# Scaling the GLA output early, two token tiles at a time through a small staging buffer with write-back to DRAM

A Trainium2 kernel in raw Bass, reviewed for correctness before it was run.

## The reference

~~~python
import math
import jax, jax.numpy as jnp
from jax import lax
import numpy as np
D_MODEL = 1024
BATCH = 1
SEQ = 1024
DEPTH = 2
A_HEADS = 8
A_HEAD_DIM = 64
A_WIDTH = A_HEADS * A_HEAD_DIM
IDX_HEADS = 8
IDX_DIM = 64
TOPK_MAX = 256
Q_BLOCK = 128
REL_BUCKETS = 32
REL_MAX_DIST = 128
B_HEADS = 4
B_KEY_DIM = 64
B_VAL_DIM = 128
B_KEY_WIDTH = B_HEADS * B_KEY_DIM
B_VAL_WIDTH = B_HEADS * B_VAL_DIM
GATE_RANK = 16
GATE_NORMALIZER = 16.0
GLA_CHUNK = 64
LRU_WIDTH = D_MODEL
LRU_BLOCKS = 4
LRU_BLOCK_DIM = LRU_WIDTH // LRU_BLOCKS
CONV_WIDTH = 4
LRU_C = 8.0
EPS = 1e-6
N_EVEN = (DEPTH + 1) // 2
N_ODD = DEPTH // 2
EVEN_SPLIT_SIZES = (
    A_WIDTH, A_WIDTH, A_WIDTH, A_WIDTH,
    IDX_HEADS * IDX_DIM, IDX_DIM, IDX_HEADS,
    B_KEY_WIDTH, B_KEY_WIDTH, B_VAL_WIDTH,
    B_VAL_WIDTH, GATE_RANK,
)
EVEN_IN = sum(EVEN_SPLIT_SIZES)
MIX_WIDTH_EVEN = A_WIDTH + B_VAL_WIDTH
kernel_name = "hybrid_dsa_gla_rglru_sandwich"
def split_points(sizes):
    pts, acc = [], 0
    for sz in sizes[:-1]:
        acc += sz
        pts.append(acc)
    return pts
def rmsnorm(x, w):
    xf = x.astype(jnp.float32)
    y = xf * lax.rsqrt(jnp.mean(xf * xf, axis=-1, keepdims=True) + EPS)
    return (y * w.astype(jnp.float32)).astype(x.dtype)
def t5_bucket(rel):
    n = jnp.maximum(rel, 0)
    max_exact = REL_BUCKETS // 2
    nf = jnp.maximum(n, 1).astype(jnp.float32)
    large = max_exact + (jnp.log(nf / max_exact) / math.log(REL_MAX_DIST / max_exact)
                         * (REL_BUCKETS - max_exact)).astype(jnp.int32)
    large = jnp.minimum(large, REL_BUCKETS - 1)
    return jnp.where(n < max_exact, n, large)
def dsa_attention(q, k, v, q_idx, k_idx, w_idx, rel_table):
    b, s, h, dh = q.shape
    topk = min(TOPK_MAX, s // 4)
    nblk = s // Q_BLOCK
    key_pos = jnp.arange(s)
    def to_blocks(t):
        return jnp.moveaxis(t.reshape(b, nblk, Q_BLOCK, *t.shape[2:]), 1, 0)
    def block_fn(args):
        qb, qib, wb, blk = args
        q_pos = blk * Q_BLOCK + jnp.arange(Q_BLOCK)
        causal = key_pos[None, :] <= q_pos[:, None]
        il = jnp.einsum('bthd,bsd->bths', qib, k_idx).astype(jnp.float32) * IDX_DIM ** -0.5
        score = jnp.einsum('bth,bths->bts', wb.astype(jnp.float32), jax.nn.relu(il))
        score = jnp.where(causal[None], score, -jnp.inf)
        _, idx = lax.top_k(score, topk)
        valid = idx <= q_pos[None, :, None]
        k_sel = jax.vmap(lambda kk, ii: kk[ii])(k, idx)
        v_sel = jax.vmap(lambda vv, ii: vv[ii])(v, idx)
        bias = rel_table[t5_bucket(q_pos[None, :, None] - idx)].astype(jnp.float32)
        logits = jnp.einsum('bthd,btkhd->bthk', qb, k_sel).astype(jnp.float32) * dh ** -0.5
        logits = logits + jnp.moveaxis(bias, -1, -2)
        logits = jnp.where(valid[:, :, None, :], logits, -jnp.inf)
        p = jax.nn.softmax(logits, axis=-1).astype(v.dtype)
        return jnp.einsum('bthk,btkhd->bthd', p, v_sel)
    outs = lax.map(block_fn, (to_blocks(q), to_blocks(q_idx), to_blocks(w_idx),
                              jnp.arange(nblk)))
    return jnp.moveaxis(outs, 0, 1).reshape(b, s, h, dh)
def gla_chunked(q, k, v, log_a):
    b, s, h, dk = q.shape
    dv = v.shape[-1]
    c = GLA_CHUNK
    n = s // c
    f32 = jnp.float32
    def chunk(t):
        return t.astype(f32).reshape(b, n, c, h, t.shape[-1])
    qc = chunk(q) * dk ** -0.5
    kc, vc, gc = chunk(k), chunk(v), chunk(log_a)
    G = jnp.cumsum(gc, axis=2)
    G_last = G[:, :, -1:]
    q_dec = qc * jnp.exp(G)
    k_dec = kc * jnp.exp(-G)
    k_tail = kc * jnp.exp(G_last - G)
    A = jnp.einsum('bnihd,bnjhd->bnhij', q_dec, k_dec)
    mask = jnp.tril(jnp.ones((c, c), dtype=bool))
    A = jnp.where(mask, A, 0.0)
    o_intra = jnp.einsum('bnhij,bnjhv->bnihv', A, vc)
    chunk_state = jnp.einsum('bnjhd,bnjhv->bnhdv', k_tail, vc)
    decay = jnp.exp(G_last[:, :, 0])
    def step(S, inp):
        d, u = inp
        return d[..., None] * S + u, S
    S0 = jnp.zeros((b, h, dk, dv), f32)
    _, S_prev = lax.scan(step, S0, (jnp.moveaxis(decay, 1, 0), jnp.moveaxis(chunk_state, 1, 0)))
    S_prev = jnp.moveaxis(S_prev, 0, 1)
    o_inter = jnp.einsum('bnihd,bnhdv->bnihv', q_dec, S_prev)
    return (o_intra + o_inter).reshape(b, s, h, dv)
def head_rmsnorm(o):
    of = o.astype(jnp.float32)
    return of * lax.rsqrt(jnp.mean(of * of, axis=-1, keepdims=True) + EPS)
def causal_dwconv(x, w, bias):
    s = x.shape[1]
    xp = jnp.pad(x, ((0, 0), (CONV_WIDTH - 1, 0), (0, 0)))
    y = xp[:, 0:s] * w[0]
    for j in range(1, CONV_WIDTH):
        y = y + xp[:, j:j + s] * w[j]
    return y + bias
def rglru(x, w_a, b_a, w_x, b_x, lam):
    b, s, w = x.shape
    xb = x.reshape(b, s, LRU_BLOCKS, LRU_BLOCK_DIM)
    r = jax.nn.sigmoid((jnp.einsum('bsnd,nde->bsne', xb, w_a).reshape(b, s, w) + b_a).astype(jnp.float32))
    i = jax.nn.sigmoid((jnp.einsum('bsnd,nde->bsne', xb, w_x).reshape(b, s, w) + b_x).astype(jnp.float32))
    log_a = -LRU_C * r * jax.nn.softplus(-lam.astype(jnp.float32))
    a = jnp.exp(log_a)
    mult = jnp.sqrt(-jnp.expm1(2.0 * log_a))
    u = mult * (i * x.astype(jnp.float32))
    def combine(e1, e2):
        a1, b1 = e1
        a2, b2 = e2
        return a1 * a2, a2 * b1 + b2
    _, hs = lax.associative_scan(combine, (a, u), axis=1)
    return hs.astype(x.dtype)
def setup_inputs(seed: int = 0) -> dict:
    key = jax.random.key(seed)
    ks = jax.random.split(key, 20)
    f32 = jnp.float32
    def nrm(k, shape, scale):
        return jax.random.normal(k, shape, f32) * scale
    u = jax.random.uniform(ks[16], (N_ODD, LRU_WIDTH), f32, 0.9, 0.999)
    a0 = u ** (1.0 / LRU_C)
    return {
        'x': nrm(ks[0], (BATCH, SEQ, D_MODEL), 1.0),
        'rel_bias': nrm(ks[1], (REL_BUCKETS, A_HEADS), 0.2),
        'pre_norm': 1.0 + nrm(ks[2], (DEPTH, D_MODEL), 0.05),
        'post_norm': 1.0 + nrm(ks[3], (DEPTH, D_MODEL), 0.05),
        'even_w_in': nrm(ks[4], (N_EVEN, D_MODEL, EVEN_IN), D_MODEL ** -0.5),
        'even_gate_w2': nrm(ks[5], (N_EVEN, GATE_RANK, B_KEY_WIDTH), GATE_RANK ** -0.5),
        'even_gate_b2': nrm(ks[6], (N_EVEN, B_KEY_WIDTH), 0.1),
        'even_w_out': nrm(ks[7], (N_EVEN, MIX_WIDTH_EVEN, D_MODEL), MIX_WIDTH_EVEN ** -0.5),
        'odd_w_in': nrm(ks[8], (N_ODD, D_MODEL, 2 * LRU_WIDTH), D_MODEL ** -0.5),
        'odd_conv_w': nrm(ks[9], (N_ODD, CONV_WIDTH, LRU_WIDTH), CONV_WIDTH ** -0.5),
        'odd_conv_b': nrm(ks[10], (N_ODD, LRU_WIDTH), 0.02),
        'odd_w_a': nrm(ks[11], (N_ODD, LRU_BLOCKS, LRU_BLOCK_DIM, LRU_BLOCK_DIM), LRU_BLOCK_DIM ** -0.5),
        'odd_b_a': nrm(ks[12], (N_ODD, LRU_WIDTH), 0.02),
        'odd_w_x': nrm(ks[13], (N_ODD, LRU_BLOCKS, LRU_BLOCK_DIM, LRU_BLOCK_DIM), LRU_BLOCK_DIM ** -0.5),
        'odd_b_x': nrm(ks[14], (N_ODD, LRU_WIDTH), 0.02),
        'odd_lambda': jnp.log(a0) - jnp.log1p(-a0),
        'odd_w_out': nrm(ks[15], (N_ODD, LRU_WIDTH, D_MODEL), LRU_WIDTH ** -0.5),
    }
def reference(x, rel_bias, pre_norm, post_norm, even_w_in, even_gate_w2, even_gate_b2,
              even_w_out, odd_w_in, odd_conv_w, odd_conv_b, odd_w_a, odd_b_a, odd_w_x,
              odd_b_x, odd_lambda, odd_w_out):
    b, s, _ = x.shape
    even_pts = split_points(EVEN_SPLIT_SIZES)
    for layer in range(DEPTH):
        h = rmsnorm(x, pre_norm[layer])
        if layer % 2 == 0:
            e = layer // 2
            proj = h @ even_w_in[e]
            (aq, ak, av, ag, iq, ik, iw, bq, bk, bv, bg, blr) = jnp.split(proj, even_pts, axis=-1)
            a_out = dsa_attention(
                aq.reshape(b, s, A_HEADS, A_HEAD_DIM),
                ak.reshape(b, s, A_HEADS, A_HEAD_DIM),
                av.reshape(b, s, A_HEADS, A_HEAD_DIM),
                iq.reshape(b, s, IDX_HEADS, IDX_DIM), ik,
                iw * IDX_HEADS ** -0.5, rel_bias)
            a_out = a_out.reshape(b, s, A_WIDTH) * jax.nn.silu(ag)
            gate_logit = (blr @ even_gate_w2[e] + even_gate_b2[e]).astype(jnp.float32)
            log_a = jax.nn.log_sigmoid(gate_logit) / GATE_NORMALIZER
            g_out = gla_chunked(
                bq.reshape(b, s, B_HEADS, B_KEY_DIM),
                bk.reshape(b, s, B_HEADS, B_KEY_DIM),
                bv.reshape(b, s, B_HEADS, B_VAL_DIM),
                log_a.reshape(b, s, B_HEADS, B_KEY_DIM))
            g_out = head_rmsnorm(g_out).reshape(b, s, B_VAL_WIDTH).astype(x.dtype) * jax.nn.silu(bg)
            mix = jnp.concatenate([a_out, g_out], axis=-1) @ even_w_out[e]
        else:
            o = layer // 2
            proj = h @ odd_w_in[o]
            xr, g = jnp.split(proj, [LRU_WIDTH], axis=-1)
            xr = causal_dwconv(xr, odd_conv_w[o], odd_conv_b[o])
            hr = rglru(xr, odd_w_a[o], odd_b_a[o], odd_w_x[o], odd_b_x[o], odd_lambda[o])
            mix = (hr * jax.nn.silu(g)) @ odd_w_out[o]
        x = x + rmsnorm(mix, post_norm[layer])
    return x
_drawn_inputs = setup_inputs
def setup_inputs(seed=0):
    import zlib
    import numpy as np
    out = dict(_drawn_inputs(seed))
    spreads = {}
    factors = {'rel_bias': 3.087, 'odd_b_a': 22.387, 'odd_b_x': 8.0}
    for name, (base, spread) in spreads.items():
        noise = np.random.default_rng([zlib.crc32(name.encode()), seed]).standard_normal(out[name].shape)
        drawn = base * np.exp(spread * noise) if base else spread * noise
        out[name] = __import__('jax').numpy.asarray(drawn.astype(out[name].dtype))
    for name, factor in factors.items():
        out[name] = (out[name] * factor).astype(out[name].dtype)
    return out
~~~

## The kernel before

This version passed the check below.

Parts that the change does not touch are left out, as marked.

~~~python
from contextlib import ExitStack, contextmanager
from itertools import zip_longest
import numpy as np
import concourse.bass as bass
from concourse import mybir
F32 = mybir.dt.float32
F32R = mybir.dt.float32r
BF16 = mybir.dt.bfloat16
I32 = mybir.dt.int32
ALU = mybir.AluOpType
ACT = mybir.ActivationFunctionType
P = 128
T = 1024
D = 1024
NT = T // P
KD = D // P
HALF = 512
A_HEADS, A_DIM = 8, 64
PAIRS = A_HEADS // 2
TOPK = 256
B_HEADS, B_KEY, B_VAL = 4, 64, 128
CHUNK = 64
NCH = T // CHUNK
RANK = 16
BUCKETS, MAX_DIST = 32, 128
NEAR = 2 * P
LRU_BLOCKS = 4
EPS = 1e-6
LRU_C = 8.0
NEG = -3.0e38
AQ, AK, AV, AG = 0, 512, 1024, 1536
IQ, IK, BQ, BV, BG, BLR = 2048, 2560, 2632, 3144, 3656, 4168
IW_BLR_AT = 96
QBS = list(range(TOPK // P, NT))
GROUPS = ([2, 5, 7], [3, 4, 6])
COL = {qb: n for n, qb in enumerate(GROUPS[0] + GROUPS[1])}
BITS = 31
LOGIT_SCALE = (A_DIM ** -0.5, 1.0)
# ... lines 39 to 56 left out
def build(nc, x, rel_bias, pre_norm, post_norm, even_w_in, even_gate_w2, gate_b2, even_w_out,
          odd_w_in, odd_channels, odd_w_a, odd_w_x, odd_w_out, near_buckets, out):
    ctx = ExitStack()
    KB = 1024
    BASE = 16512
# ... lines 62 to 65 left out
    def dram(name, shape):
        return nc.dram_tensor(name, shape, F32).ap()
    def sem(name):
        return ctx.enter_context(nc.semaphore(name))
# ... lines 70 to 102 left out
    score = at("score", [P, o1], F32, R3)
    low_mask = at("low_mask", [P, 3 * P], F32, R3 + o1 * 4)
    nearm = at("nearm", [P, NT, NEAR], BF16, R3 + (o1 + 3 * P) * 4)
    v = at("v", [P, NT, A_HEADS * A_DIM], F32, R3 + (o1 + 3 * P) * 4 + 4 * KB)
    def score_of(qb):
        return score[:, sc_off[qb]:sc_off[qb] + (qb + 1) * P]
    def mask_of(qb):
        return score_of(qb) if qb in QBS else low_mask[:, qb * P:(2 * qb + 1) * P]
    bqk = at("bqk", [P, 4, T], F32, R1)
    bv = at("bv", [P, NT, B_HEADS * B_VAL], F32, R1 + 16 * KB)
    gst = at("gst", [P, 2, HALF], F32, R1 + 40 * KB)
    g_sig = at("g_sig", [P, HALF], F32, R1 + 46 * KB)
    wq = at("wq", [P, NT, A_HEADS], F32, R1 + 62 * KB)
    SM = R1 + 62 * KB + 256
    cand = at("cand", [P, 6], I32, SM)
    rej = at("rej", [P, 6], I32, SM + 32)
    cnt = at("cnt", [P, 6], F32, SM + 64)
    need = at("need", [P, 6], F32, SM + 96)
    eqt = at("eqt", [P, T], BF16, R1 + 60 * KB)
    rank = at("rank", [P, T], F32, R1 + 56 * KB)
    junk1 = at("junk1", [P, 3, T], BF16, R1 + 56 * KB)
    kdec = at("kdec", [P, 2, T], F32, R1 + 48 * KB)
    g_a = at("g_a", [P, T], F32, R1 + 36 * KB)
    g_b = at("g_b", [P, T], F32, R1 + 44 * KB)
    g_n0 = at("g_n0", [P, T], F32, R1 + 44 * KB)
    g_n1 = at("g_n1", [P, T], F32, R1 + 40 * KB)
    g_c = at("g_c", [P, T], F32, R2 + 20 * KB)
    kn = at("kn", [P, 2, 2, P], F32, R1 + 44 * KB)
    g_d = at("g_d", [P, T], F32, R1 + 32 * KB)
    gjunk = at("gjunk", [P, B_HEADS, B_VAL], BF16, R2 + 19 * KB)
    reset = at("reset", [P, T], BF16, R2 + 16 * KB)
    tri = at("tri", [P, P], I32, R2 + 18 * KB)
    tri_f = at("tri_f", [P, P], F32, R2 + 18 * KB + 512)
    att = at("att", [P, 2, B_HEADS, P], F32, R2 + 32 * KB)
    state = at("state", [P, 4, 2, B_VAL], F32, R2 + 36 * KB)
    g_st = at("g_st", [P, 2, B_HEADS * B_VAL], F32, R1 + 32 * KB)
    qkH = [at("qkH0", [P, 2, T], F32R, R1 + 16 * KB), at("qkH1", [P, 2, T], F32R, R2 + 16 * KB)]
    qkL = [at("qkL0", [P, 2, T], F32R, R1 + 24 * KB), at("qkL1", [P, 2, T], F32R, R2 + 32 * KB)]
    prob = at("prob", [P, 4, T], F32, R1 + 36 * KB)
    pT = at("pT", [P, 2, HALF], F32, R1 + 32 * KB)
    near = at("near", [P, 4, NEAR], F32, R1 + 52 * KB)
    mixT = at("mixT", [P, KD, T], F32, R1)
    a_gate = at("a_gate", [P, T], F32, R1 + 56 * KB)
    rl_wide = at("rl_wide", [P, P], F32, R1 + 62 * KB + 512)
    rl = at("rl", [P, 2, 2, A_DIM], F32, R1 + 63 * KB)
    a_gate_0 = at("a_gate_0", [P, T], F32, R1 + 8 * KB)
    g_back = [at(f"g_back{i}", [P, NT // 2, B_HEADS * B_VAL], F32, R2 + off * KB) for i, off in enumerate((8, 24))]
    msH = at("msH", [P, 2, KD, P], F32R, R2 + 16 * KB)
    msL = at("msL", [P, 2, KD, P], F32R, R2 + 32 * KB)
    xt1 = at("xt1", [P, 2, D], F32, R3)
    tmp1 = at("tmp1", [P, 2, D], F32, R3 + 8 * KB)
    hn1 = at("hn1", [P, 2, D], F32, R3 + 16 * KB)
    junk2 = at("junk2", [P, D], BF16, R3 + 24 * KB)
    wpre1 = at("wpre1", [P, D], F32, R3 + 26 * KB)
    wpost = at("wpost", [P, D], F32, R3 + 33280)
    h1H = at("h1H", [P, KD, T], F32R, R1 + 16 * KB)
    h1L = [at("h1L0", [P, KD // 2, T], F32R, R1), at("h1L1", [P, KD // 2, T], F32R, R1 + 48 * KB)]
    w_slot_H = [at(f"w_slot_H{i}", [P, KD, P], F32R, R2 + off * KB) for i, off in enumerate((8, 12, 16))]
    w_slot_L = [at(f"w_slot_L{i}", [P, KD, P], F32R, R2 + off * KB) for i, off in enumerate((24, 28, 20))]
    xr = at("xr", [P, 2, T + 4], F32, R2 + 32 * KB)
    gw_raw = at("gw_raw", [P, 2, 2, 2 * P], F32, R3 + 1 * KB)
    gwH = at("gwH", [P, 2, 2, 2 * P], F32R, R3 + 5 * KB)
    gwL = at("gwL", [P, 2, 2, 2 * P], F32R, R3 + 9 * KB)
    t_r = at("t_r", [P, 2, T], F32, R3 + 13 * KB)
    t_i = at("t_i", [P, 2, T], F32, R3 + 21 * KB)
    t_a = at("t_a", [P, 2, T], F32, R3 + 29 * KB)
    silu_g = at("silu_g", [P, 2, T], F32, R0 + 56 * KB)
    ys_at = [R2 + 32 * KB, R2 + 36 * KB] + [R0 + (40 + 4 * i) * KB for i in range(4)] + [R0 + 32 * KB, R0 + 36 * KB]
    ysH = [at(f"ysH{k}", [P, T], F32R, ys_at[k]) for k in range(KD)]
    ysL = [at(f"ysL{k}", [P, T], F32R, R0 + 4 * k * KB) for k in range(KD)]
    w2_at = [(R3 + 5 * KB, R3 + 9 * KB), (R2 + 12 * KB, R2 + 28 * KB), (R2 + 16 * KB, R2 + 20 * KB)]
    w2_at += [(R1 + 8 * i * KB, R1 + (8 * i + 4) * KB) for i in range(KD - 3)]
    w2oH = [at(f"w2oH{k}", [P, D], F32R, w2_at[k][0]) for k in range(KD)]
    w2oL = [at(f"w2oL{k}", [P, D], F32R, w2_at[k][1]) for k in range(KD)]
    wpost2 = at("wpost2", [P, D], F32, R3 + 1 * KB)
    xt2 = at("xt2", [P, 2, D], F32, R0 + 56 * KB)
    tmp2 = at("tmp2", [P, 2, D], F32, R3 + 21 * KB)
    junk3 = at("junk3", [P, D], BF16, R3 + 29 * KB)
    ident = at("ident", [P, P], F32, R4)
    small = at("small", [P, 200], F32, R4 + 512)
    epst, onet = small[:, 0:1], small[:, 1:2]
    ssq, rms, rstd = small[:, 2:10], small[:, 10:18], small[:, 18:26]
    mx, nmx, lsum, inv = small[:, 176:180], small[:, 180:184], small[:, 30:34], small[:, 172:174]
    b2 = small[:, 34:36]
    decay = small[:, 36:68].rearrange("p (a c) -> p a c", a=2)
    gssq, grms, grstd = small[:, 68:100], small[:, 100:132], small[:, 132:164]
    odd_par = small[:, 68:132]
    conv_w = small[:, 68:100].rearrange("p (c j) -> p c j", j=4)
    conv_b, bias_a, bias_x = small[:, 100:108], small[:, 108:116], small[:, 116:124]
    lam, lam_e, lam_p, lam_n = (small[:, 124 + 8 * n:132 + 8 * n] for n in range(4))
    lam_z = small[:, 164:172]
    ps = ctx.enter_context(nc.psum_tensor("ps", [P, 8, HALF], F32))
    bias_d = dram("bias_d", [A_HEADS, P, 3 * P])
    gate_d = dram("gate_d", [KD, P, T])
    gla_d = dram("gla_d", [T, B_HEADS * B_VAL])
    x1_d = dram("x1_d", [T, D])
    w_even = even_w_in[0].rearrange("(k p) n -> p k n", p=P)
# ... lines 200 to 202 left out
    C_AV, C_BV, C_BQK, C_AG, C_BG, C_PAIR, C_WOE, C_ODD, C_WOO = 4, 8, 12, 16, 20, 24, 32, 40, 56
    BQK_ORDER = (0, 2, 1, 3)
    def dst_slot(c):
        return c % 4 if c < C_BQK else c % 2
    N_IQ = C_AV + 1
    FIRST = [(c, hf) for hf in range(2) for c in range(N_IQ)]
    PRODUCTS = [("first", q) for q in range(2 * N_IQ)] + [("iw",)]
# ... lines 210 to 215 left out
    BY_DVE = ("first", "iw", "pair")
# ... lines 217 to 226 left out
            i, n = divmod(c - C_AV, 4)
            return nth_product(("av", "bv")[i], n // 2, NT - 1)
        if c < C_AG:
            return nth_product("bqk", BQK_ORDER[c - C_BQK], 1)
        if c < C_PAIR:
            return nth_product("g", c, 1)
        return nth_product("pair", (c - C_PAIR) // 2, 2 + c % 2)
    def before_in_slot(c):
        return c - 4 if c < C_BQK else (c - 4 if c < C_BQK + 2 else c - 2)
    def gla_at(t):
        turned = 7 * t // 4 + 1
        return turned, turned + 1, min(turned + 3, 15)
    MASK_BESIDE = (29, 31, 34, 38, 42, 44, 48, 52)
    STATE_BESIDE = (31, 32, 36, 40, 44, 46, 50, 54)
    INDEXED = []
    for n in range(len(QBS) * PAIRS):
        INDEXED.append(("score", QBS[n // PAIRS], n % PAIRS))
        if n % 3 == 2:
            INDEXED.append(("av", 0, n // 3))
    small_in = sem("small_in")
    x_in = [sem(f"x_in{t}") for t in range(NT)]
    raw_in = [sem("raw_in0"), sem("raw_in1")]
    mixed_in, mixed_pad, mixed_hi, mixed_lo = sem("mixed_in"), sem("mixed_pad"), sem("mixed_hi"), sem("mixed_lo")
    w_hi, w_lo = sem("w_hi"), sem("w_lo")
    const_done = sem("const_done")
    rms_ready, h_ready, h_turned, hh_done, hl_done = (sem(n) for n in ("rms_ready", "h_ready", "h_turned", "hh_done", "hl_done"))
    proj_full, proj_high, proj_free = sem("proj_full"), sem("proj_high"), sem("proj_free")
    bias_sum, bias_row, bias_out = sem("bias_sum"), sem("bias_row"), sem("bias_out")
    ik_twice = sem("ik_twice")
    sc_full, relu_done, acc_done, diag_done = (sem(n) for n in ("sc_full", "relu_done", "acc_done", "diag_done"))
    mask_ready, mask_low, near_base = sem("mask_ready"), sem("mask_low"), sem("near_base")
    gate_out = [sem("gate_out0"), sem("gate_out1")]
    w2_in = sem("w2_in")
    gla_const, ln_ready, cum_ready, exp_ready, decs_ready = (sem(n) for n in ("gla_const", "ln_ready", "cum_ready", "exp_ready", "decs_ready"))
    kn_full, kn_ready, att_full, att_ready, u_full, st_ready, o_full, o_out, gla_norm, gla_scaled = (
        sem(n) for n in ("kn_full", "kn_ready", "att_full", "att_ready", "u_full", "st_ready", "o_full", "o_out", "gla_norm", "gla_scaled"))
    silu_done = sem("silu_done")
    gla_root, proj_copied = sem("gla_root"), sem("proj_copied")
    gla_out = [sem("gla_out0"), sem("gla_out1")]
    near_in = [sem(f"near_in{i}") for i in range(4)]
    near_ready = sem("near_ready")
    s_full, s_masked, max_ready, exp_done = ([sem(f"{n}{e}") for e in range(2)] for n in ("s_full", "s_masked", "max_ready", "exp_done"))
    turn_full, turn_out, pv_done, out_done = sem("turn_full"), sem("turn_out"), sem("pv_done"), sem("out_done")
    rl_ready, rl_full = sem("rl_ready"), sem("rl_full")
    a_gate_in, a_gate_0_in, a_gated = [sem("a_gate_in0"), sem("a_gate_in1")], sem("a_gate_0_in"), sem("a_gated")
    b_gate_in = [sem(f"b_gate_in{j}") for j in range(KD // 2)]
    g_back_in = [sem("g_back_in0"), sem("g_back_in1")]
    b_turned, b_gated = sem("b_turned"), sem("b_gated")
    ms_first = sem("ms_first")
    row_in, units_begun = sem("row_in"), sem("units_begun")
    ms_hi, ms_lo, mix_full, post_rms, post_done, x1_ready = (sem(n) for n in ("ms_hi", "ms_lo", "mix_full", "post_rms", "post_done", "x1_ready"))
    x1_in, x1_out = [sem("x1_in0"), sem("x1_in1")], [sem("x1_out0"), sem("x1_out1")]
    rms1_ready, h1_ready, h1_turned, h1h_done, h1l_done = (sem(n) for n in ("rms1_ready", "h1_ready", "h1_turned", "h1h_done", "h1l_done"))
    par_in, lam_1, lam_3 = sem("par_in"), sem("lam_1"), sem("lam_3")
    gw_in, gw_hi, gw_lo, gw_used = sem("gw_in"), sem("gw_hi"), sem("gw_lo"), sem("gw_used")
    xr_ready, conv_done, xch_done, xcl_done = sem("xr_ready"), sem("conv_done"), sem("xch_done"), sem("xcl_done")
    odd_full, xr_pad, sgg_done, silu_g_done = sem("odd_full"), sem("xr_pad"), sem("sgg_done"), sem("silu_g_done")
    input_gated, recurred = sem("input_gated"), sem("recurred")
    gate_full, gate_sig, decay_done, tanh_done, ratio_done, mult_done, y_done = (
        sem(n) for n in ("gate_full", "gate_sig", "decay_done", "tanh_done", "ratio_done", "mult_done", "y_done"))
    x2_in, o2_out = [sem("x2_in0"), sem("x2_in1")], [sem("o2_out0"), sem("o2_out1")]
    ys_hi, ys_lo, mix2_full, post2_rms, post2_done, x2_ready = (sem(n) for n in ("ys_hi", "ys_lo", "mix2_full", "post2_rms", "post2_done", "x2_ready"))
    dve_step, act_step, pool_step, pe_step = sem("dve_step"), sem("act_step"), sem("pool_step"), sem("pe_step")
    ODD_SEQ = [(0, 0), (0, 1), (1, 0), (1, 1), (0, 2), (0, 3), (2, 0), (2, 1),
               (1, 2), (1, 3), (3, 0), (3, 1), (2, 2), (2, 3), (3, 2), (3, 3)]
    ODD_HALVES = [(0, 0), (1, 0), (0, 1), (1, 1)] + [(i, hf) for i in range(2, len(ODD_SEQ)) for hf in range(2)]
    ODD_BANK = [0, 1, 6, 7]
    W2_BANK = [2, 4, 0, 6]
    def odd_half(n, m, hf):
        return ODD_HALVES.index((ODD_SEQ.index((n, m)), hf))
    def evictions(i):
        conv = sum(ODD_SEQ[c][1] < 2 for c, hf in ODD_HALVES[:i + 1])
        return conv, i + 1 - conv
    ATT_BANK, O_BANK = 2, 4
    S_BANK = [2, 4]
    IX_BANK = [2, 4, 6]
    TURN_BANK = [1, 6]
    def GATE_BANK(pr, hf):
        return 2 + 2 * pr + hf
    def PAIR_BANK(p, f):
        return 7 if (p, f) == (0, 1) else 0
    def keys(qb):
        return max(NEAR, (qb + 1) * P)
    NW = PAIRS * NT
    BLOCKS, blocks_of = [], []
    for n in range(NW):
        qb = n % NT
        blocks_of.append([])
        for first in range(0, qb + 1, 4):
            blocks_of[-1].append(len(BLOCKS))
            BLOCKS.append((n, first, min(4, qb + 1 - first)))
    def buffer_of(n, e):
        return 2 * e + n % 2
    def column_of(n, e):
        return n % 2 * 2 + e
    B_PIECES = [(j, hf) for hf in range(2) for j in range(KD // 2)]
# ... lines 323 to 335 left out
    def _(sp):
# ... lines 337 to 373 left out
            load_raw(c)
        sp.wait_ge(proj_free, low_count("first", 2 * N_IQ - 1))
        sp.dma_start(ikH[64:P, :].bitcast(F32), ikH[0:64, :].bitcast(F32)).then_inc(ik_twice, 16)
        sp.dma_start(ikL[64:P, :].bitcast(F32), ikL[0:64, :].bitcast(F32)).then_inc(ik_twice, 16)
        for c in range(8, C_AG + 3):
            load_raw(c)
        def store_gla(t):
            sp.wait_ge(o_out, t + 1)
            sp.dma_start(gla_d[t * P:(t + 1) * P, :], g_st[:, t % 2, :]).then_inc(gla_out[t % 2], 16)
        for c in range(C_AG, C_PAIR):
            for hf in range(2):
                sp.wait_ge(silu_done, 2 * (c - C_AG) + hf + 1)
                sp.dma_start(gate_d[c - C_AG, :, hf * HALF:(hf + 1) * HALF], gst[:, hf, :]).then_inc(gate_out[hf], 16)
                if hf == 0 and c >= C_AG + 3:
                    store_gla(c - C_AG - 3)
            load_raw(c + 3)
        for t in range(5, NT):
            store_gla(t)
        def load_near(p):
            for e in range(2):
                if p >= 2:
                    sp.wait_ge(near_ready, 2 * ((p - 2) * NT + NT - 1) + e + 1)
                sp.dma_start(near[:, p % 2 * 2 + e, :], bass.AP(tensor=bias_d.tensor, offset=(2 * p + e) * P * 3 * P + P - 1,
                                                                ap=[[3 * P - 1, P], [1, NEAR]])).then_inc(near_in[p % 2 * 2 + e], 16)
        sp.wait_ge(bias_out, 16)
        sp.wait_ge(proj_full, nth_product("pair", 0, 0) + 1)
        def load_a_gate(p, hf):
            if p == 1:
                sp.wait_ge(mask_ready, len(QBS))
            else:
                sp.wait_ge(out_done, (p - 1) * NT + 4 * (hf + 1))
            cols = slice(hf * HALF, (hf + 1) * HALF)
            sp.dma_start(a_gate[:, cols], gate_d[p, :, cols]).then_inc(a_gate_in[hf], 16)
        def load_b_gate(j):
            sp.dma_start(mixT[:, KD // 2 + j, :], gate_d[KD // 2 + j]).then_inc(b_gate_in[j], 16)
        load_near(0)
        load_near(1)
        load_raw(C_PAIR + 3)
        sp.wait_ge(o_out, NT)
        for hf in range(2):
            sp.wait_ge(gate_out[hf], 16 * KD)
        sp.dma_start(a_gate_0[:, :], gate_d[0]).then_inc(a_gate_0_in, 16)
        load_raw(C_PAIR + 4)
        load_raw(C_PAIR + 5)
        sp.wait_ge(gla_norm, 1)
        sp.dma_start(odd_par, odd_channels).then_inc(par_in, 16)
        for hf in range(2):
            load_a_gate(1, hf)
        load_near(2)
        load_raw(C_PAIR + 6)
        load_raw(C_PAIR + 7)
        load_a_gate(2, 0)
        load_near(3)
        load_a_gate(2, 1)
        load_raw(C_WOE)
        load_raw(C_WOE + 1)
        load_a_gate(3, 0)
        for e in range(2):
            sp.wait_ge(s_full[e], NT * (PAIRS - 1))
        load_b_gate(0)
        sp.wait_ge(proj_full, len(PRODUCTS))
        for t in range(2):
            sp.wait_ge(gla_out[t], 16 * NT // 2)
        for i in range(2):
            sp.dma_start(g_back[i][:, :, :], gla_d[i * HALF:(i + 1) * HALF, :].rearrange("(t p) n -> p t n", p=P)).then_inc(g_back_in[i], 16)
        load_raw(C_WOE + 2)
        load_b_gate(1)
        load_raw(C_WOE + 3)
        load_a_gate(3, 1)
        load_b_gate(2)
        load_b_gate(3)
        for k in range(4, KD):
            load_raw(C_WOE + k)
        load_raw(C_ODD)
        load_raw(C_ODD + 1)
        sp.wait_ge(out_done, NW)
        sp.dma_start(wpost[:, :], row(post_norm[0])).then_inc(row_in, 16)
        sp.dma_start(wpre1[:, :], row(pre_norm[1])).then_inc(row_in, 16)
        load_raw(C_ODD + 2)
        load_raw(C_ODD + 3)
        for t in range(NT + 2):
            if t < NT:
                if t >= 2:
                    sp.wait_ge(x1_out[t % 2], 16 * (t // 2))
                    sp.wait_ge(h1_ready, t - 1)
                sp.dma_start(xt1[:, t % 2, :], x[0, t * P:(t + 1) * P, :]).then_inc(x1_in[t % 2], 16)
            if t >= 1 and t - 1 < NT:
                u = t - 1
                sp.wait_ge(x1_ready, u + 1)
                sp.dma_start(x1_d[u * P:(u + 1) * P, :], xt1[:, u % 2, :]).then_inc(x1_out[u % 2], 16)
        for e in range(2):
            sp.wait_ge(x1_out[e], 16 * NT // 2)
        sp.wait_ge(h1_ready, NT)
        def load_gates(n):
            for g, w in enumerate((odd_w_a, odd_w_x)):
                sp.dma_start(gw_raw[:, g, :, :], w[0, n].rearrange("(k p) e -> p k e", p=P)).then_inc(gw_in, 16)
        load_gates(0)
        for i in range(4, len(ODD_SEQ)):
            if i in (5, 9, 13):
                sp.wait_ge(gw_lo, i // 4)
                load_gates(i // 4)
            load_raw(C_ODD + i)
        load_raw(C_WOO)
        load_raw(C_WOO + 1)
        sp.wait_ge(gw_lo, LRU_BLOCKS)
        sp.dma_start(wpost2[:, :], row(post_norm[1])).then_inc(row_in, 16)
        for k in range(2, KD):
            load_raw(C_WOO + k)
        sp.wait_ge(y_done, KD)
# ... lines 483 to 492 left out
    def _(pool):
# ... lines 494 to 515 left out
        for c in range(4):
            low(c)
        pool.wait_ge(mixed_hi, 1)
        pool.tensor_tensor(mxL[:, :, :], rawm[:, :, :], mxH[:, :, :].bitcast(F32), ALU.subtract).then_inc(mixed_lo, 1)
        low(4)
        low(5)
        for n, qb in enumerate(QBS):
            pool.wait_ge(acc_done, A_HEADS * (n + 1))
            diag = score_of(qb)[:, qb * P:(qb + 1) * P]
            pool.affine_select(out=diag, in_=diag, compare_op=ALU.is_ge, fill=NEG, base=0,
                               pattern=[[-1, P]], channel_multiplier=1).then_inc(diag_done, 1)
            if n in (1, 2):
                low(C_AV + 1 + n)
            if n == 0:
                pool.memset(low_mask[:, :], 0.0).then_inc(pool_step, 1)
                pool.wait_ge(pool_step, 2)
                for b in range(2):
                    pool.affine_select(out=mask_of(b), in_=mask_of(b), compare_op=ALU.is_ge, fill=NEG, base=b * P,
                                       pattern=[[-1, (b + 1) * P]], channel_multiplier=1).then_inc(mask_low, 1)
        pool.wait_ge(mask_low, 2)
        pool.tensor_copy(nearm[:, 0, P:NEAR], mask_of(0)).then_inc(near_base, 1)
        pool.tensor_copy(nearm[:, 1, :], mask_of(1)).then_inc(near_base, 1)
        for c in range(8, C_BQK + 2):
            low(c)
        pool.wait_ge(proj_full, nth_product("bqk", BQK_ORDER[0], 0))
        pool.memset(tri_f[:, :], 0.0).then_inc(pool_step, 1)
        pool.memset(reset[:, :], 1.0).then_inc(pool_step, 1)
        pool.wait_ge(pool_step, 4)
        pool.memset(reset[:, 0:T:CHUNK], 0.0).then_inc(gla_const, 1)
        pool.affine_select(out=tri_f[:, :], in_=tri_f[:, :], compare_op=ALU.is_gt, fill=1.0, base=0,
                           pattern=[[-1, P]], channel_multiplier=1).then_inc(pool_step, 1)
        pool.wait_ge(pool_step, 5)
        pool.memset(tri_f[0:64, 64:P], 0.0).then_inc(pool_step, 1)
        pool.wait_ge(pool_step, 6)
        pool.tensor_copy(tri[:, :], tri_f[:, :]).then_inc(gla_const, 1)
        pool.memset(att[:, :, :, :], 0.0).then_inc(gla_const, 1)
        pool.memset(state[:, 0, :, :], 0.0).then_inc(gla_const, 1)
        for c in range(C_BQK + 2, C_AG + 2):
            low(c)
        for i in range(KD):
            for hf in range(2):
                pool.wait_ge(proj_copied, copy_count("g", C_AG + i, hf))
                pool.tensor_tensor(gst[:, hf, :], gst[:, hf, :], g_sig[:, :], ALU.mult).then_inc(silu_done, 1)
            low(C_AG + 2 + i)
        def scale_gla(t):
            pool.wait_ge(gla_norm, 1)
            pool.wait_ge(g_back_in[t // 4], 16)
            gn = g_back[t // 4][:, t % 4, :].rearrange("p (h n) -> p h n", h=B_HEADS)
            rs = grstd[:, t * B_HEADS:(t + 1) * B_HEADS].unsqueeze(2).to_broadcast([P, B_HEADS, B_VAL])
            pool.tensor_tensor(gn, gn, rs, ALU.mult).then_inc(gla_scaled, 1)
        def near_bias(n, e):
            p, qb = divmod(n, NT)
            w = min(NEAR, (qb + 1) * P)
            pool.wait_ge(near_in[p % 2 * 2 + e], 16 * (p // 2 + 1))
            if e:
                pool.wait_ge(s_masked[0], n + 1)
            elif p:
                pool.wait_ge(s_masked[1], n - NT + 1)
            dst = mask_of(qb)[:, (qb + 1) * P - w:]
            pool.tensor_tensor(dst, nearm[:, qb, NEAR - w:NEAR], near[:, p % 2 * 2 + e, NEAR - w:NEAR], ALU.add).then_inc(near_ready, 1)
        def near_first(n):
            if n in QBS:
                pool.wait_ge(mask_ready, QBS.index(n) + 1)
                pool.tensor_copy(nearm[:, n, :], mask_of(n)[:, (n - 1) * P:(n + 1) * P]).then_inc(near_base, 1)
            if n < NT:
                pool.wait_ge(near_base, n + 1)
            near_bias(n, 0)
        near_first(0)
        for a in range(NW + 2):
            if a < NW:
                near_bias(a, 1)
            if a + 1 < NW:
                near_first(a + 1)
            if 26 <= a < 30:
                for t in range(2):
                    scale_gla(2 * (a - 26) + t)
            for p in range(1, PAIRS):
                for j in range(2):
                    if a == ended[p - 1, 2 + j] + 1:
                        low(C_PAIR + 2 * p + j)
            if 25 <= a < 33:
                low(C_WOE + a - 25)
        for t in range(1, NT):
            if t == 2:
                low(C_ODD)
                low(C_ODD + 1)
            pool.wait_ge(ms_hi, t + 1)
            if t >= 2:
                pool.wait_ge(mix_full, t - 1)
            pool.tensor_tensor(msL[:, t % 2, :, :], mixT[:, :, t * P:(t + 1) * P], msH[:, t % 2, :, :].bitcast(F32),
                               ALU.subtract).then_inc(ms_lo, 1)
        def low_gates(n):
            pool.wait_ge(gw_hi, n + 1)
            pool.tensor_tensor(gwL[:, :, :, :], gw_raw[:, :, :, :], gwH[:, :, :, :].bitcast(F32), ALU.subtract).then_inc(gw_lo, 1)
        for i in range(2, len(ODD_SEQ)):
            if i == 3:
                low_gates(0)
            if i in (7, 11, 15):
                low_gates(i // 4)
            low(C_ODD + i)
        for k in range(KD):
            low(C_WOO + k)
    @block.scalar
    def _(act):
        def high(c):
            act.wait_ge(raw_in[c % 2], 16 * (c // 2 + 1))
            if C_WOE <= c < C_ODD or c >= C_WOO:
                k = c - (C_WOE if c < C_ODD else C_WOO)
                if c < C_ODD:
                    act.wait_ge(proj_full, len(PRODUCTS))
                    act.activation(woH[:, k, :], raw_row[:, c % 2, :], ACT.Copy).then_inc(w_hi, 1)
                else:
                    act.wait_ge(gate_full, 4 * LRU_BLOCKS)
                    if k >= 2:
                        act.wait_ge(odd_full, len(ODD_HALVES) - (2 if k == 2 else 0))
                    act.activation(w2oH[k][:, :], raw_row[:, c % 2, :], ACT.Copy).then_inc(w_hi, 1)
                return
            if c >= C_ODD:
                i = c - C_ODD
                if i == 2:
                    act.wait_ge(mix_full, NT)
                if i >= 3:
# ... lines 638 to 788 left out
        def gla_result(u):
# ... lines 790 to 792 left out
            if u >= 2:
                act.wait_ge(gla_out[u % 2], 16 * (u // 2))
            act.activation(g_st[:, u % 2, :].rearrange("p (j e n) -> p e j n", j=2, e=2),
                           ps[:, O_BANK:O_BANK + 2, 0:NEAR].rearrange("p e (j n) -> p e j n", j=2), ACT.Copy)
            for h in range(B_HEADS):
                ins = act.activation(gjunk[:, h, :], ps[:, O_BANK + h % 2, h // 2 * B_VAL:(h // 2 + 1) * B_VAL], ACT.Square,
                                     accum_out=gssq[:, u * B_HEADS + h:u * B_HEADS + h + 1])
            ins.then_inc(o_out, 1)
        for i in range(16):
# ... lines 802 to 820 left out
        act.wait_ge(o_out, NT)
        act.activation(grms, gssq, ACT.Sqrt, bias=epst, scale=1.0 / B_VAL).then_inc(gla_root, 1)
        def split_pair(p, f):
            hf, j = divmod(f, 2)
# ... lines 825 to 835 left out
        def copy_turned(g, e):
            m = BLOCKS[g][2]
            act.wait_ge(turn_full, 2 * g + e + 1)
            if g == 0:
                for t in range(2):
                    act.wait_ge(gla_out[t], 8 * NT)
            else:
                act.wait_ge(pv_done, 2 * g)
# ... lines 844 to 846 left out
        for a in range(NW + 2):
# ... lines 848 to 861 left out
            if a == 30:
                act.wait_ge(par_in, 16)
                act.wait_ge(gla_scaled, NT)
                own(act.activation(lam_e, lam, ACT.Abs))
                act.activation(lam_e, lam_e, ACT.Exp, scale=-1.0).then_inc(lam_1, 1)
# ... lines 867 to 929 left out
        def decays(n):
            act.wait_ge(gate_sig, 4 * n + 4)
            for j in range(2):
                J = 2 * n + j
# ... lines 934 to 1000 left out
    def _(dve):
# ... lines 1002 to 1095 left out
        def gla_state(t):
            for c in (2 * t, 2 * t + 1):
# ... lines 1098 to 1104 left out
                for pr in range(2):
                    ins = dve.scalar_tensor_tensor(state[:, (c + 1) % 4, pr, :], state[:, c % 4, pr, :], decay[:, pr, c:c + 1],
                                                   ps[:, 6 + c % 2, pr * B_VAL:(pr + 1) * B_VAL], ALU.mult, ALU.add)
                ins.then_inc(st_ready, 1)
        def beside(n):
# ... lines 1110 to 1284 left out
        def convolve(n, j):
            J = 2 * n + j
# ... lines 1287 to 1370 left out
    def _(pe):
# ... lines 1372 to 1511 left out
        def gla_update(t):
# ... lines 1513 to 1515 left out
            for pr in range(2):
                four = [pe.matmul(ps[64 * e:64 * e + 64, 6 + cc, pr * P:(pr + 1) * P],
                                  kn[64 * cc:64 * cc + 64, t % 2, pr, 64 * e:64 * e + 64],
                                  bv[64 * cc:64 * cc + 64, t, (2 * pr + e) * B_VAL:(2 * pr + e + 1) * B_VAL],
                                  start=True, stop=True) for cc in range(2) for e in range(2)]
            for ins in four:
                ins.then_inc(u_full, 1)
        def gla_output(u):
# ... lines 1524 to 1528 left out
            for pr in range(2):
                cols = slice(pr * B_VAL, (pr + 1) * B_VAL)
                for cc in range(2):
                    c = 2 * u + cc
# ... lines 1533 to 1536 left out
                for e in range(2):
                    h = 2 * pr + e
                    last = pe.matmul(ps[:, O_BANK + e, cols], att[:, u % 2, h, :], bv[:, u, h * B_VAL:(h + 1) * B_VAL],
                                     start=False, stop=True)
            last.then_inc(o_full, 1)
# ... lines 1542 to 1555 left out
                    pe.wait_ge(st_ready, NCH - 2)
                else:
                    pe.wait_ge(proj_free, low_count("pair", p, f) - 1)
            last = weights_first(PAIR_BANK(p, f), (wH[:, j], wL[:, j]), hf, ks=range(2 * part, 2 * part + 2))
            if part == 3:
                last.then_inc(proj_full, 1)
        def head_logits(n):
            p, qb = divmod(n, NT)
            toks = slice(qb * P, (qb + 1) * P)
            h, l = qkH[p % 2], qkL[p % 2]
            pe.wait_ge(proj_free, low_count("pair", p, 1 if qb < NT // 2 else 3))
            if n:
                for e in range(2):
                    pe.wait_ge(s_masked[e], n)
            both = side_by_side([head_product(e, S_BANK[e], keys(qb), (h[:, 0, toks], l[:, 0, toks]), (h[:, 1, :], l[:, 1, :]))
                                 for e in range(2)])
            for e, ins in enumerate(both):
                ins.then_inc(s_full[e], 1)
        def turn(g):
            n, first, m = BLOCKS[g]
            for e in range(2):
                if first == 0:
                    pe.wait_ge(exp_done[e], n + 1)
                if g:
                    pe.wait_ge(turn_out, 2 * (g - 1) + e + 1)
                for i in range(m):
                    last = pe.transpose(ps[:, TURN_BANK[e], i * P:(i + 1) * P],
                                        prob[:, buffer_of(n, e), (first + i) * P:(first + i + 1) * P], ident[:, :])
                last.then_inc(turn_full, 1)
        def spread_inverse(n):
            pe.wait_ge(rl_ready, n + 1)
            if n:
                pe.wait_ge(out_done, n)
            pe.transpose(ps[:, 7, P:2 * P], rl[:, n % 2, :, :], ident[:, :]).then_inc(rl_full, 1)
        def weigh(g):
            n, first, m = BLOCKS[g]
            p, qb = divmod(n, NT)
            pe.wait_ge(turn_out, 2 * g + 2)
            for i in range(m):
                kb = first + i
                both = [pe.matmul(ps[e * A_DIM:(e + 1) * A_DIM, 7, 0:P], v[:, kb, (2 * p + e) * A_DIM:(2 * p + e + 1) * A_DIM],
                                  pT[:, e, i * P:(i + 1) * P], start=kb == 0, stop=kb == qb) for e in range(2)]
            for ins in both:
                ins.then_inc(pv_done, 1)
        def turn_gla(i):
            j, hf = B_PIECES[i]
            pe.wait_ge(gla_scaled, 4 * hf + 4)
            if i:
                pe.wait_ge(b_gated, i)
            else:
                pe.wait_ge(proj_free, low_count("pair", PAIRS - 1, 3))
            for t in range(NT // 2):
                last = pe.transpose(ps[:, 0, t * P:(t + 1) * P], g_back[hf][:, t, j * P:(j + 1) * P], ident[:, :])
            last.then_inc(b_turned, 1)
        for f in range(2):
            for part in range(4):
                pair_part(0, f, part)
        pe.wait_ge(o_out, NT)
        for a in range(NW + 2):
            parts = filler(a)
            groups = blocks_of[a - 1] if 1 <= a <= NW else []
            if a < NW:
                head_logits(a)
            for i, g in enumerate(groups):
                turn(g)
                if parts:
                    pair_part(*parts.pop(0))
                if i == 0:
                    if pieces_at(a)[0] is not None:
                        turn_gla(pieces_at(a)[0])
                    spread_inverse(a - 1)
                weigh(g)
            for part in parts:
                pair_part(*part)
            if pieces_at(a)[1] is not None:
                turn_gla(pieces_at(a)[1])
        pe.wait_ge(out_done, NW)
        pe.wait_ge(w_lo, C_ODD)
        def out_tile(t, s, mh, ml, woh, wol, lo_done, freed, full):
            if isinstance(t, int) and t == 0:
                pe.wait_ge(ms_first, 1)
            else:
                pe.wait_ge(lo_done, t)
            if freed is not None:
                pe.wait_ge(freed, t - 1)
            for hf in range(2):
                cols = slice(hf * HALF, (hf + 1) * HALF)
                for k in range(KD):
                    last = three(ps[:, S_BANK[s] + hf, :], (mh[:, s, k, :], ml[:, s, k, :]), (woh[:, k, cols], wol[:, k, cols]), k, KD)
            last.then_inc(full, 1)
        def turn_h1(t, s):
            pe.wait_ge(h1_ready, t + 1)
            if not (isinstance(t, int) and t == 0):
# ... lines 1649 to 1728 left out
_WHOLE = ["x", "rel_bias", "pre_norm", "post_norm", "even_w_in", "even_gate_w2", "even_w_out", "odd_w_in",
# ... lines 1730 to 1753 left out
def kernel(**inputs):
# ... lines 1755 to 1759 left out
    for name, a in arrays.items():
        feeds[f"in_{name}"] = a
        args[name] = nc.dram_tensor(f"in_{name}", a.shape, mybir.dt.from_np(a.dtype), kind="ExternalInput").ap()
    args["out"] = nc.dram_tensor("out_0", (1, T, D), F32, kind="ExternalOutput").ap()
# ... lines 1764 to 1767 left out
~~~

## The change

The head-RMS scaling of the GLA output moves from late in the attention loop (steps 26 to 29) to steps 1, 3, 5 and 7, when Pool has less queued. SP brings two token tiles of `gla_d` at a time into a 4 KB buffer `g_two`, Pool multiplies them by `grstd`, and SP stores them back in place. `g_back` later loads values that are already scaled, so the PE transposes wait only for that load and no longer for Pool.

~~~diff
--- before.py
+++ after.py
@@ -145,8 +145,9 @@
     a_gate = at("a_gate", [P, T], F32, R1 + 56 * KB)
     rl_wide = at("rl_wide", [P, P], F32, R1 + 62 * KB + 512)
     rl = at("rl", [P, 2, 2, A_DIM], F32, R1 + 63 * KB)
     a_gate_0 = at("a_gate_0", [P, T], F32, R1 + 8 * KB)
+    g_two = at("g_two", [P, 2, B_HEADS * B_VAL], F32, R1 + 12 * KB)
     g_back = [at(f"g_back{i}", [P, NT // 2, B_HEADS * B_VAL], F32, R2 + off * KB) for i, off in enumerate((8, 24))]
     msH = at("msH", [P, 2, KD, P], F32R, R2 + 16 * KB)
     msL = at("msL", [P, 2, KD, P], F32R, R2 + 32 * KB)
     xt1 = at("xt1", [P, 2, D], F32, R3)
@@ -269,9 +270,9 @@
     turn_full, turn_out, pv_done, out_done = sem("turn_full"), sem("turn_out"), sem("pv_done"), sem("out_done")
     rl_ready, rl_full = sem("rl_ready"), sem("rl_full")
     a_gate_in, a_gate_0_in, a_gated = [sem("a_gate_in0"), sem("a_gate_in1")], sem("a_gate_0_in"), sem("a_gated")
     b_gate_in = [sem(f"b_gate_in{j}") for j in range(KD // 2)]
-    g_back_in = [sem("g_back_in0"), sem("g_back_in1")]
+    g_back_in, two_in, scaled_out = [sem("g_back_in0"), sem("g_back_in1")], sem("two_in"), sem("scaled_out")
     b_turned, b_gated = sem("b_turned"), sem("b_gated")
     ms_first = sem("ms_first")
     row_in, units_begun = sem("row_in"), sem("units_begun")
     ms_hi, ms_lo, mix_full, post_rms, post_done, x1_ready = (sem(n) for n in ("ms_hi", "ms_lo", "mix_full", "post_rms", "post_done", "x1_ready"))
@@ -416,8 +417,17 @@
         load_raw(C_PAIR + 4)
         load_raw(C_PAIR + 5)
         sp.wait_ge(gla_norm, 1)
         sp.dma_start(odd_par, odd_channels).then_inc(par_in, 16)
+        for t in range(2):
+            sp.wait_ge(gla_out[t], 16 * NT // 2)
+        for u in range(NT // 2):
+            two = gla_d[2 * u * P:(2 * u + 2) * P, :].rearrange("(t p) n -> p t n", p=P)
+            if u:
+                sp.wait_ge(scaled_out, 16 * u)
+            sp.dma_start(g_two[:, :, :], two).then_inc(two_in, 16)
+            sp.wait_ge(gla_scaled, 2 * u + 2)
+            sp.dma_start(two, g_two[:, :, :]).then_inc(scaled_out, 16)
         for hf in range(2):
             load_a_gate(1, hf)
         load_near(2)
         load_raw(C_PAIR + 6)
@@ -431,10 +441,9 @@
         for e in range(2):
             sp.wait_ge(s_full[e], NT * (PAIRS - 1))
         load_b_gate(0)
         sp.wait_ge(proj_full, len(PRODUCTS))
-        for t in range(2):
-            sp.wait_ge(gla_out[t], 16 * NT // 2)
+        sp.wait_ge(scaled_out, 16 * NT // 2)
         for i in range(2):
             sp.dma_start(g_back[i][:, :, :], gla_d[i * HALF:(i + 1) * HALF, :].rearrange("(t p) n -> p t n", p=P)).then_inc(g_back_in[i], 16)
         load_raw(C_WOE + 2)
         load_b_gate(1)
@@ -558,10 +567,10 @@
                 pool.tensor_tensor(gst[:, hf, :], gst[:, hf, :], g_sig[:, :], ALU.mult).then_inc(silu_done, 1)
             low(C_AG + 2 + i)
         def scale_gla(t):
             pool.wait_ge(gla_norm, 1)
-            pool.wait_ge(g_back_in[t // 4], 16)
-            gn = g_back[t // 4][:, t % 4, :].rearrange("p (h n) -> p h n", h=B_HEADS)
+            pool.wait_ge(two_in, 16 * (t // 2 + 1))
+            gn = g_two[:, t % 2, :].rearrange("p (h n) -> p h n", h=B_HEADS)
             rs = grstd[:, t * B_HEADS:(t + 1) * B_HEADS].unsqueeze(2).to_broadcast([P, B_HEADS, B_VAL])
             pool.tensor_tensor(gn, gn, rs, ALU.mult).then_inc(gla_scaled, 1)
         def near_bias(n, e):
             p, qb = divmod(n, NT)
@@ -585,11 +594,11 @@
             if a < NW:
                 near_bias(a, 1)
             if a + 1 < NW:
                 near_first(a + 1)
-            if 26 <= a < 30:
+            if a in (1, 3, 5, 7):
                 for t in range(2):
-                    scale_gla(2 * (a - 26) + t)
+                    scale_gla(a - 1 + t)
             for p in range(1, PAIRS):
                 for j in range(2):
                     if a == ended[p - 1, 2 + j] + 1:
                         low(C_PAIR + 2 * p + j)
@@ -1598,9 +1607,9 @@
             for ins in both:
                 ins.then_inc(pv_done, 1)
         def turn_gla(i):
             j, hf = B_PIECES[i]
-            pe.wait_ge(gla_scaled, 4 * hf + 4)
+            pe.wait_ge(g_back_in[hf], 16)
             if i:
                 pe.wait_ge(b_gated, i)
             else:
                 pe.wait_ge(proj_free, low_count("pair", PAIRS - 1, 3))
~~~

## The check

The check is the build for the chip, then a run in the instruction-level simulator with its race detector on. The run must end, and the outputs must be finite and agree with the reference within bounds. The ways it can end:

A. it passes
B. a data race: two accesses to the same memory (SBUF, PSUM or DRAM) that nothing orders, a PSUM bank conflict among them
C. a semaphore race: a wait that different increments can meet, or an increment or clear that is not ordered with a wait and can change what the wait sees
D. deadlock or hang: instructions wait on each other for ever, whether the build finds the cycle, the simulator stops, or the run times out
E. NaN or inf turns up in an output or on the way
F. wrong values: finite, but they differ from the reference by more than the check allows
G. a read of memory that was never written or still holds another tile's data, or an access out of bounds
H. the build refuses the kernel: no space, an operand or instruction that the hardware rules do not allow, or a check of the builder such as low-precision accumulation
I. the chip stops the program with an error

## The review, before the run

**Order of waits between SP and Pool (least trusted).** Pool now blocks inside its attention loop on a DMA that SP issues. At `a = 1` it runs `scale_gla(0)`, which holds `pool.wait_ge(two_in, 16 * (t // 2 + 1))`, so it needs `two_in` at 16.

SP issues that first load only after `load_raw(C_PAIR + 4)`, `load_raw(C_PAIR + 5)` and the `gla_norm` wait.

The body of `load_raw` is not shown. The raw staging has two buffers, however: `raw_row[:, c % 2, :]`, and `raw_in[c % 2]` reaching `16 * (c // 2 + 1)`. Pool's `low(c)` reads raw to form the low part. A load of chunk c must therefore wait for `low(c - 2)`.
- `load_raw(C_PAIR + 3)` needs `low(C_PAIR + 1)`. The gate loop's `low(C_AG + 2 + i)` runs up to 16+2+7 = 25 = C_PAIR+1, so this is done before the attention loop.
- `load_raw(C_PAIR + 4)` needs `low(C_PAIR + 2)`.
- `load_raw(C_PAIR + 5)` needs `low(C_PAIR + 3)`.

The last two lows are issued only inside Pool's attention loop, under `if a == ended[p - 1, 2 + j] + 1` with p = 1. PE's prologue computes only f = 0 and 1 of pair 0 (`for f in range(2)`). Products f = 2 and 3 are filler at `a >= 0`, so `ended[0, 2]` and `ended[0, 3]` are at least 0 and the lows come at `a >= 1`. Within one trip the scaling stands above the lows, so even a low at `a == 1` comes after `scale_gla(0)`.

The cycle is: Pool at `a = 1` waits for `two_in`; SP waits at `load_raw(C_PAIR + 4)` for `low(C_PAIR + 2)`; that low stands behind Pool's wait. No other engine increments `two_in` or performs that low. DVE, ACT and PE then stall for want of `near_ready`. The old placement at `a = 26` was far past these lows.

**`g_two` against `mixT[:, 3, :]`.** `g_two` at R1+12 KB is exactly `mixT[:, 3, :]`, first written as pair-3 output at n = 24. The last store reads `g_two` and increments `scaled_out`. Only SP waits for 64, after `s_full` reaches 24 and `proj_full` is complete. `load_a_gate(3, 0)` is issued before that wait. No visible wait gives the n = 24 writer the end of that store. By the Trainium skill's DMA: Bandwidth & Descriptors page, completion is not FIFO per issuing engine. This is a plausible race, but it lies well beyond `a = 1`.

**Checked and safe.**
- `g_two` over `bqk[:, 3]`: SP has passed `o_out >= NT`, and the last GLA matmul precedes that.
- `g_two` is 2·512·4 = 4 KB and ends at R1+16 KB, where `qkH0` starts. `a_gate_0` ends at R1+12 KB.
- Loads follow all `gla_d` stores: `gla_out[t]` reaches 64 on each semaphore, four stores each.
- Trip counts: `two_in` reaches 16(u+1) with one load in flight. `gla_scaled` reaches 2u+2 before store u. `scaled_out` reaches 16u before load u.
- Tile order: `scale_gla(a - 1 + t)` gives 0 to 7, and `t % 2` matches the pair layout.
- `gla_d` in place: the store follows the load through `two_in`, Pool and `gla_scaled`. `g_back` waits for all 64 of `scaled_out`.
- `turn_gla` waits for `g_back_in[hf]` at 16, one load each.
- `lam_e` over `grstd`: ACT still waits for `gla_scaled` at NT.
- Numerics: the same float32 product, stored and reloaded unchanged.

Chances: A 6%, B 9%, C 1%, D 81%, E 0.5%, F 1%, G 1%, H 0.3%, I 0.2%.

Forecast: D

## The result

The version deadlocked.

~~~text
DeadlockException: Deadlock detected!
simulate(): machine quiescent with 8 timeline(s) still parked — deadlock:
  core 0 I-1617: parked on DeviceAcquire { device: Engine { engine: Activation, component: WAIT_STAGE }, role: OTHER, parts: DeviceParts { mask: 65535, mode: 0 } }
  core 0 I-1617: parked on SemWait { wait: SyncWait { sync_type: semaphore, id: 170, ant_name: Some("max_ready1"), wait_mode: sem_ge_imm, wait_value: Some(3), wait_reg: None }, receive_overhead_ns: 8 }
  core 0 I-1619: parked on DeviceAcquire { device: Engine { engine: Activation, component: WAIT_STAGE }, role: OTHER, parts: DeviceParts { mask: 65535, mode: 0 } }
  core 0 I-318: parked on SemWait { wait: SyncWait { sync_type: semaphore, id: 116, ant_name: Some("w_lo"), wait_mode: sem_ge_imm, wait_value: Some(27), wait_reg: None }, receive_overhead_ns: 0 }
  core 0 I-3392: parked on SemWait { wait: SyncWait { sync_type: semaphore, id: 164, ant_name: Some("near_ready"), wait_mode: sem_ge_imm, wait_value: Some(6), wait_reg: None }, receive_overhead_ns: 11 }
  core 0 I-685: parked on SemWait { wait: SyncWait { sync_type: semaphore, id: 189, ant_name: Some("two_in"), wait_mode: sem_ge_imm, wait_value: Some(16), wait_reg: None }, receive_overhead_ns: 35 }
  core 0 I-687: parked on DeviceAcquire { device: Engine { engine: Pool, component: WAIT_STAGE }, role: OTHER, parts: DeviceParts { mask: 65535, mode: 0 } }
  core 0 I-7167: parked on SemWait { wait: SyncWait { sync_type: semaphore, id: 116, ant_name: Some("w_lo"), wait_mode: sem_ge_imm, wait_value: Some(27), wait_reg: None }, receive_overhead_ns: 12 }
  Core 0: SP waits for PL, PL waits for SP.
  The program has branches, so an instruction said to be still to come may never run.
  Core 0: SP is stuck at I-318 (DMACopy, kernel.py:357): w_lo (Sem116) is 26 and must be >= 27. PL I-690 (TensorTensor, kernel.py:516) would add 1, but comes 3 instructions after I-685, where PL is stuck; 37 more instructions would add to it.
  Core 0: PL is stuck at I-685 (TensorTensor, kernel.py:574): two_in (Sem189) is 0 and must be >= 16. SP I-325 (DMACopy, kernel.py:427) would add 16, but comes 4 instructions after I-318, where SP is stuck; 3 more instructions would add to it.
  Core 0: DVE is stuck at I-3392 (EventSemaphore, just before kernel.py:1196): near_ready (Sem164) is 5 and must be >= 6. PL I-693 (TensorTensor, kernel.py:584) would add 1, but comes 5 instructions after I-685, where PL is stuck; 58 more instructions would add to it.
[cut]
~~~

## The repair

A later version passed the same check. Against the failing version:

~~~diff
--- before.py
+++ after.py
@@ -589,27 +589,27 @@
             if n < NT:
                 pool.wait_ge(near_base, n + 1)
             near_bias(n, 0)
         near_first(0)
         for a in range(NW + 2):
             if a < NW:
                 near_bias(a, 1)
             if a + 1 < NW:
                 near_first(a + 1)
-            if a in (1, 3, 5, 7):
+            if 4 <= a < 8:
                 for t in range(2):
-                    scale_gla(a - 1 + t)
+                    scale_gla(2 * (a - 4) + t)
             for p in range(1, PAIRS):
                 for j in range(2):
                     if a == ended[p - 1, 2 + j] + 1:
                         low(C_PAIR + 2 * p + j)
-            if 25 <= a < 33:
-                low(C_WOE + a - 25)
+            if 26 <= a < 34:
+                low(C_WOE + a - 26)
         for t in range(1, NT):
             if t == 2:
                 low(C_ODD)
                 low(C_ODD + 1)
             pool.wait_ge(ms_hi, t + 1)
             if t >= 2:
                 pool.wait_ge(mix_full, t - 1)
             pool.tensor_tensor(msL[:, t % 2, :, :], mixT[:, :, t * P:(t + 1) * P], msH[:, t % 2, :, :].bitcast(F32),
                                ALU.subtract).then_inc(ms_lo, 1)
~~~

## Which parts matter

Each of these was run through the same check:

- only the part of the repair at lines 598 to 600 (from `if a in (1, 3, 5, 7):`) of the failing version: passed the check
- only the part of the repair at lines 605 to 606 (from `if 25 <= a < 33:`) of the failing version: deadlocked, as before

## Why

The fault is where the scaling sits in Pool's loop: `if a in (1, 3, 5, 7):` with `scale_gla(a - 1 + t)`. It puts a wait for an SP load ahead of a Pool instruction that SP needs before it can issue that load.

**SP order.** `load_raw(C_PAIR + 4)` and `load_raw(C_PAIR + 5)` come first, then the `gla_norm` wait, the `odd_par` load and the `gla_out` waits. Only then comes `sp.dma_start(g_two[:, :, :], two).then_inc(two_in, 16)`.

**Pool order at `a = 1`.** `near_bias(1, 1)` and `near_first(2)` come first, then `scale_gla(0)` and `scale_gla(1)`, then the test that leads to `low(C_PAIR + 2 * p + j)`. `scale_gla(0)` holds `pool.wait_ge(two_in, 16 * (t // 2 + 1))`, that is 16.

**The tool's numbers.**
- SP is at I-318 with `w_lo` at 26, needing 27. With one increment per chunk, 26 means chunks 0 to 25 are done, so the missing one is chunk 26, `low(C_PAIR + 2)`. With two raw slots (`raw_row[:, c % 2, :]`), that low frees the slot for chunk 28, `load_raw(C_PAIR + 4)`. The remaining lows number 64 − 26 = 38, which is the tool's one plus "37 more".
- Pool is at I-685 with `two_in` at 0. `near_ready` at 5 gives the trip: one from `near_first(0)`, two at `a = 0`, and `near_bias(1, 1)` and `near_first(2)` at `a = 1`. Pool therefore stands at `scale_gla(0)` of trip 1.
- The low, I-690, is 3 instructions behind I-685. I-693, which would raise `near_ready`, is 5 behind. If I-693 is the next such addition, it is `near_bias(2, 1)` at the top of trip 2. The low then falls in trip 1, just below the scaling.

The loop closes as follows. Pool waits in `scale_gla(0)` for SP's load, which is 4 instructions beyond SP's stop. SP stops for `low(C_PAIR + 2)`, which is 3 instructions beyond Pool's stop. Neither can move. DVE, needing `near_ready` at 6, is only a follower, and so is the Activation wait on `max_ready1`.

**The repair.** The part at lines 598 to 600 decides: alone it passed. Under `if 4 <= a < 8:` the first scaling comes in trip 4, behind `low(C_PAIR + 2)`. `load_raw(C_PAIR + 5)` should by the same slot rule need `low(C_PAIR + 3)`, and the passing run shows that this too is reached before SP must issue the first `g_two` load. `scale_gla(2 * (a - 4) + t)` still covers tiles 0 to 7. After the first load, SP's loop waits only for `gla_scaled` and `scaled_out`, so two tiles per trip form no new cycle. This removes the cycle by program order; it does not silence the checker.

The part at lines 605 to 606, which moves the `C_WOE` lows from trips 25–32 to 26–33, has nothing to do with the fault: alone it deadlocked as before.

**Not settled.** The value of `ended[0, 3]` is not printed, so whether trip 2 or 3 would do for the first scaling is open (not run). Moving the `g_two` loop ahead of `load_raw(C_PAIR + 4)` might also break the cycle; not run. What the shift of the `C_WOE` lows gains is not shown.

## On a chip

Yes, a chip would hang as well: each engine runs its own instruction stream in order and both waits are unsatisfiable, so this is not an objection of the checker only. This rests on the code's semaphore order and on the Trainium skill's Debugging Trainium Hangs page, which names an unsatisfiable set of semaphore waits as a cause of kernel hangs; no chip run is shown.

## The review in hindsight

The forecast and its cause were right. The deciding step was to read the two-slot reuse rule out of `raw_row[:, c % 2, :]`, giving "`load_raw(C_PAIR + 4)` needs `low(C_PAIR + 2)`", and then to place that low in Pool's loop: "Within one trip the scaling stands above the lows, so even a low at `a == 1` comes after `scale_gla(0)`." The tool's 26 against 27 on `w_lo` confirms the first, and I-690 behind I-685 the second.

There is one small flaw. "DVE, ACT and PE then stall for want of `near_ready`" is too uniform. I-7167 is parked directly on `w_lo` at 27, and by elimination of the engines stopped elsewhere it is probably PE, waiting for the same missing low.

The suspected race between the last `g_two` store and `mixT[:, 3, :]` was not reported: the repair leaves that code alone, and the repaired version passed with the race detector on. The waits of the n = 24 writer are not printed, so what orders the two accesses is not shown.

## What to carry to other kernels

When work in one engine's queue is moved earlier and now waits for a load from another queue, list what that load stands behind in its own queue, slot-reuse waits included. Then find where the releasing instructions sit in the first engine's code, down to the order within one loop trip. If any of them comes after the new wait, the two queues deadlock. A staging buffer with two slots makes the load of chunk c depend on the consumer of chunk c − 2, so count that semaphore with real numbers.
